# A change to a kernel

A Trainium2 kernel in raw Bass. Each change is traced through the code before it is run; then its result is given, and at the end why.

## The inputs

From the reference program:

~~~python
D_MODEL = 1024
BATCH = 1
SEQ = 256
DEPTH = 2
DEC_BATCH = 8
DEC_SEQ = 8
PAST_LEN = 2048
PAGE_SIZE = 128
GM_WIDTH = 1024
GM_GROUPS = 4
GM_GROUP_DIM = GM_WIDTH // GM_GROUPS
GM_CHUNK = 128
HG_HEADS = 8
HG_DK = 128
HG_DV = 128
HG_WIDTH = HG_HEADS * HG_DK
HG_CHUNK = 64
D_FF = 2816
N_EXPERTS = 8
TOP_K = 2
D_FF_EXPERT = 2816
N_DENSE = (DEPTH + 1) // 2
N_MOE = DEPTH // 2
IN_COLS = 2 * GM_WIDTH + 4 * HG_WIDTH + 2 * D_MODEL
EPS = 1e-6
kernel_name = "hybrid_gmlp_hgrn2_decoder_step"
_drawn_inputs = setup_inputs
def setup_inputs(seed: int = 0) -> dict:
    key = jax.random.key(seed)
    ks = jax.random.split(key, 40)
    nrm = lambda k, shape, s: jax.random.normal(k, shape, jnp.float32) * s
    d = D_MODEL
    return {
        "x_prompt": nrm(ks[0], (BATCH, SEQ, d), 1.0),
        "x_sample": nrm(ks[1], (DEC_BATCH, DEC_SEQ, d), 1.0),
        "c_prompt": nrm(ks[2], (BATCH, d), 1.0),
        "c_sample": nrm(ks[3], (DEC_BATCH, d), 1.0),
        "state_hgrn": nrm(ks[4], (DEPTH, DEC_BATCH, HG_HEADS, HG_DK, HG_DV), 0.5),
        "w_in": nrm(ks[5], (DEPTH, d, IN_COLS), d ** -0.5),
        "gm_ln_w": 1.0 + nrm(ks[6], (DEPTH, GM_WIDTH), 0.02),
        "gm_ln_b": nrm(ks[7], (DEPTH, GM_WIDTH), 0.02),
        "gm_ws": nrm(ks[8], (DEPTH, GM_GROUPS, GM_CHUNK, GM_CHUNK), GM_CHUNK ** -0.5),
        "gm_bs": 1.0 + nrm(ks[9], (DEPTH, GM_GROUPS, GM_CHUNK), 0.02),
        "hg_lb_raw": nrm(ks[10], (DEPTH, HG_WIDTH), 0.5),
        "hg_norm_w": 1.0 + nrm(ks[11], (DEPTH, HG_DV), 0.02),
        "w_branch_a": nrm(ks[12], (DEPTH, GM_WIDTH, d), GM_WIDTH ** -0.5),
        "w_branch_b": nrm(ks[13], (DEPTH, HG_WIDTH, d), HG_WIDTH ** -0.5),
        "w_out": nrm(ks[14], (DEPTH, d, d), d ** -0.5),
        "w_ada": nrm(ks[15], (DEPTH, d, 6 * d), 0.5 * d ** -0.5),
        "b_ada": nrm(ks[16], (DEPTH, 6 * d), 0.02),
        "norm_pre_mix": 1.0 + nrm(ks[17], (DEPTH, d), 0.02),
        "norm_post_mix": 1.0 + nrm(ks[18], (DEPTH, d), 0.02),
        "norm_pre_ffn": 1.0 + nrm(ks[19], (DEPTH, d), 0.02),
        "norm_post_ffn": 1.0 + nrm(ks[20], (DEPTH, d), 0.02),
        "w_ffn_gate": nrm(ks[21], (N_DENSE, d, D_FF), d ** -0.5),
        "w_ffn_up": nrm(ks[22], (N_DENSE, d, D_FF), d ** -0.5),
        "w_ffn_down": nrm(ks[23], (N_DENSE, D_FF, d), D_FF ** -0.5),
        "w_router": nrm(ks[24], (N_MOE, d, N_EXPERTS), d ** -0.5),
        "b_router": nrm(ks[25], (N_MOE, N_EXPERTS), 0.01),
        "w_exp_gate": nrm(ks[26], (N_MOE, N_EXPERTS, d, D_FF_EXPERT), d ** -0.5),
        "w_exp_up": nrm(ks[27], (N_MOE, N_EXPERTS, d, D_FF_EXPERT), d ** -0.5),
        "w_exp_down": nrm(ks[28], (N_MOE, N_EXPERTS, D_FF_EXPERT, d), D_FF_EXPERT ** -0.5),
    }
def setup_inputs(seed=0):
    import zlib
    import numpy as np
    out = dict(_drawn_inputs(seed))
    spreads = {}
    factors = {'gm_ln_w': 7.736,
     'gm_ln_b': 8.885,
     'gm_bs': 10.394,
     'hg_norm_w': 3.793,
     'norm_post_mix': 2.731,
     'norm_post_ffn': 3.095,
     'b_router': 2.852}
    for name, (base, spread) in spreads.items():
        noise = np.random.default_rng([zlib.crc32(name.encode()), seed]).standard_normal(out[name].shape)
        drawn = base * np.exp(spread * noise) if base else spread * noise
        out[name] = __import__('jax').numpy.asarray(drawn.astype(out[name].dtype))
    for name, factor in factors.items():
        out[name] = (out[name] * factor).astype(out[name].dtype)
    return out
~~~

## The kernel

This version passes the check below. Parts that the changes do not touch are left out, as marked.

~~~python
from contextlib import ExitStack
import numpy as np
import concourse.bass as bass
from concourse import mybir
F32 = mybir.dt.float32
F32R = mybir.dt.float32r
I32 = mybir.dt.int32
U8 = mybir.dt.uint8
U32 = mybir.dt.uint32
ALU = mybir.AluOpType
ACT = mybir.ActivationFunctionType
AX = mybir.AxisListType
P = 128
D = 1024
KD = D // P
TP = 256
NS, LS = 8, 8
TS = NS * LS
T = TP + TS
SEQS = 1 + NS
TT = 3
HEADS = 8
G4 = 4
FF = 2816
KF = FF // P
NE = 8
DEPTH = 2
EPS = 1e-6
CW = 256
# ... lines 30 to 37 left out
TQ = T // 4
# ... lines 39 to 65 left out
PARTS = ["f", "q", "v", "i", "u", "g", "A", "ga", "gb", "B", "O"]
COL = {"u": 0, "v": 1024, "q": 2048, "f": 3072, "i": 4096, "g": 5120, "ga": 6144, "gb": 7168}
RIDES = {("ga", 0): [(0, "o", 0), (9, "norm", 0)],
         ("ga", 1): [(0, "o", 1), (4, "within", 0), (9, "norm", 1)],
         ("ga", 2): [(0, "o", 2), (4, "read", 0), (9, "norm", 2), (9, "back", 0), (12, "step", 0), (14, "step", 1)],
         ("ga", 3): [(0, "o", 3), (4, "read", 1), (9, "back", 1), (12, "step", 2), (14, "step", 3), (15, "norm", 3)],
         ("gb", 0): [(0, "read", 2), (2, "read", 3), (5, "back", 2), (7, "back", 3),
                     (8, "step", 4), (10, "step", 5), (12, "step", 6), (14, "step", 7)],
         ("gb", 1): [(0, "read", 4), (2, "read", 5), (5, "back", 4), (7, "back", 5),
# ... lines 75 to 81 stand in the diff
LASTS = {"o": 4, "within": 4, "read": 1, "back": 1, "step": 2, "norm": 1, "spread": 1}
BASE = {}
GU_BASE, DOWN_BASE = 44, 66
for _l in range(DEPTH):
# ... lines 86 to 94 left out
RAW_UNITS, HI_UNITS = 9, 5
# ... lines 96 to 116 left out
UNITS, PLACE, ENDS, ROWS_AT, TURN_AT = weight_units()
# ... lines 118 to 126 left out
    kind, what = UNITS[n]
    return 2 * CW if kind == "weight" and DOWN_BASE <= what[0] < DOWN_BASE + 4 and what[1] == 5 else UW
C_ID, C_IOTA, C_TRI, C_UPPER, C_SEQ, C_IOTA8, C_N = 0, 128, 256, 384, 512, 520, 528
# ... lines 130 to 149 left out
class Seen:
    def __init__(self, eng):
        self.eng, self.n = eng, {}
    def next(self, sem):
        self.n[id(sem)] = self.n.get(id(sem), 0) + 1
        self.eng.wait_ge(sem, self.n[id(sem)])
# ... lines 156 to 159 left out
    def step(self, ins, sem):
        ins.then_inc(sem, 1)
        self.next(sem)
def build(nc, a, out):
    ctx = ExitStack()
    with ctx:
        sems = {}
        def sem(name):
            if name not in sems:
                sems[name] = ctx.enter_context(nc.semaphore(name))
            return sems[name]
        low = (nc.sbuf_base + 31) // 32 * 32
        def at(name, shape, dt, offset):
            return nc.alloc_sbuf_tensor_at(name, shape, dt, offset=low + offset, align_bytes=16)
# ... lines 174 to 178 left out
        O_F = O_H2 + 2 * HLB
        O_Q = O_F + 12288
        O_K = O_Q + 10240
        O_I = O_K + 10240
        O_V = O_I + 12288
# ... lines 184 to 188 left out
        SC = at("sc", [P, 2560], F32, RING + 57344)
# ... lines 190 to 210 left out
        OSQ = at("osq", [P, 512], F32, O_F + 2048)
        OS = at("os", [P, HEADS, TS], F32, O_F + 4096)
        HT = at("ht", [P, KD, T], F32, O_Q)
# ... lines 214 to 219 left out
        GS = at("gs", [P, KD, T], F32, O_V)
# ... lines 221 to 248 left out
        SW = at("sw", [P, 1], F32, O_R + 304)
# ... lines 250 to 265 left out
        CNT = at("cnt", [P, 8, NE], F32, R0 + 864)
# ... lines 267 to 272 left out
        XI = at("xi", [1, 8], I32, R0 + 1824)
        XF = at("xf", [P, 8], F32, R0 + 1856)
        o = O_M
        CF = at("cf", [P, C_N], F32, o)
# ... lines 277 to 283 stand in the diff
        MOD = at("mod", [P, ADA_SLOTS * KD, SEQS], F32, o + 3648)
        ROWS = at("rows", [P, CW], F32, o + 5952)
        VEC = at("vec", [P, 2, P], F32, o + 7104)
        RST = at("rst", [P, 512], F32, o + 8416)
        KM = at("km", [P, HEADS, P], F32, o + 8416)
        WSTR = at("wstr", [P, G4, P], F32, o + 16096)
        RSTD = at("rstd", [P, 512], F32, o + 10464)
        AM = at("am", [P, KD, SEQS], F32, o + 12512)
# ... lines 292 to 294 left out
        BP = at("bp", [P, HEADS, 2], F32, o + 13024)
# ... lines 296 to 305 left out
        PS = ctx.enter_context(nc.psum_tensor("ps", [P, 8, 512], F32))
        ident = CF[:, C_ID:C_ID + P]
        wide = {}
        for l in range(DEPTH):
            for p in PARTS:
                src = {"A": a["w_branch_a"], "B": a["w_branch_b"], "O": a["w_out"]}.get(p, a["w_in"])
# ... lines 312 to 321 left out
        aux_in, aux_out = sem("aux_in"), sem("aux_out")
        sq_made, sq_used, ms_made, std_made = sem("sq_made"), sem("sq_used"), sem("ms_made"), sem("std_made")
        dve_step = sem("dve_step")
# ... lines 325 to 345 left out
        def square_slot(n):
            return T1[:, n % 4 // 2, n % 2, :]
        mark = {}
        block = ctx.enter_context(nc.Block())
        @block.sync
        def _(sp):
# ... lines 352 to 355 left out
            def load_unit(n):
                kind, what = UNITS[n]
                if kind == "ada":
                    g, k = what
                    l, part = ADA_GROUPS[g]
                    src = ada_src[l][:, k:k + 1, part * D:(part + 1) * D]
                else:
                    c, part = what
                    if GU_BASE <= c < DOWN_BASE:
                        i, j = (c - GU_BASE) // 2, (c - GU_BASE) % 2
                        src = (gate_src, up_src)[j][:, 4 * part:4 * part + 4, i * CW:(i + 1) * CW]
                    elif DOWN_BASE <= c < DOWN_BASE + 4:
                        k = c - DOWN_BASE
                        src = down_src[:, 4 * part:min(4 * part + 4, KF), k * CW:(k + 1) * CW]
                    else:
# ... lines 371 to 373 left out
                        src = w[:, 4 * part:4 * part + 4, c0 + k * CW:c0 + (k + 1) * CW]
                if n >= RAW_UNITS:
                    sp.wait_ge(unit_used, n - RAW_UNITS + 1)
                sp.dma_start(RAW[:, n % RAW_UNITS, 0:unit_columns(n)].rearrange("p (k n) -> p k n", k=src.shape[1]),
                             src).then_inc(raw_in[n % RAW_UNITS], 16)
            last = (ENDS[BASE[0, "gb"] + 3], ENDS[DOWN_BASE - 1], ENDS[BASE[1, "gb"] + 3])
            for n in range(len(UNITS)):
                load_unit(n)
                for s in range(3):
                    first = last[s] + RAW_UNITS - 1
                    if n == first and s != 1:
                        sp.wait_ge(sem("on_made"), s // 2 + 1)
# ... lines 386 to 388 left out
            def load_job(job, e, first=False):
# ... lines 390 to 392 left out
                for n in range(PAIRS):
                    if not (first and n < RAW_RING):
                        sp.wait_ge(m_used, job * PAIRS + (n - RAW_RING + 1))
                    for j in range(2):
                        if n < GPAIRS:
                            (c0, w), k = GROUPS[n // KD], n % KD
                            src = (g, u)[j][:, k:k + 1, c0:c0 + 2 * w]
                        else:
                            w, kf = 512, 2 * (n - GPAIRS) + j
                            src = d[:, kf:kf + 1, :]
                        sp.dma_start(MRAW[:, n % RAW_RING, 2 * w * j:2 * w * (j + 1)].unsqueeze(1),
                                     src).then_inc(m_raw[n % RAW_RING], 16)
                    if first and n == RAW_RING - 1:
                        for i, t in enumerate(HM_TILES):
                            rows = P if t < 2 else TS
                            sp.wait_ge(sem("hm0_out"), i + 1)
                            sp.wait_ge(sem("hm1_out"), i + 1)
                            sp.dma_start(HD[1 + P * t:1 + P * t + rows, :], HMF[0:rows, t, :]).then_inc(hd_stored, 16)
# ... lines 411 to 430 left out
        def _(dve):
# ... lines 432 to 462 left out
            def aux():
                see.next(aux_in)
                x[0] += 1
                return 4 + (x[0] - 1) % 2
            def st(ins):
                see.step(ins, dve_step)
# ... lines 469 to 481 stand in the diff
                V.reciprocal(RSTD[:, 0:TQ], RST[:, 0:TQ]).then_inc(sem("recip_made"), 1)
                if lows is not None:
                    lo_until(lows)
                see.next(sem("rstd_spread"))
                return PS[:, bank, 0:T]
            def seq(m):
                return m[:, :, 1:SEQS].unsqueeze(3).broadcast_to([P, m.shape[1], NS, LS])
            def samples(t):
                return t[:, :, TP:T].rearrange("p k (s t) -> p k s t", s=NS)
            def over_k(rb, n):
                return rb.unsqueeze(1).broadcast_to([P, n, rb.shape[1]])
            def pre_norm_dve(l, w, shift, scale, parts, with_stats=True, lows=None):
# ... lines 494 to 496 left out
                dve.wait_ge(ada_made, max(made_group(l, shift), made_group(l, scale)))
# ... lines 498 to 510 left out
                def low_samples(h):
                    ks = slice(4 * h, 4 * h + 4)
                    see.next(sem("h_hi"))
                    V.tensor_tensor(v3(parts[1])[:, ks, TP:T], ht[:, ks, TP:T],
                                    v3(parts[0])[:, ks, TP:T].bitcast(F32), ALU.subtract)
                def low(d):
                    dve.wait_ge(sem("xr_made"), made[d])
                    see.next(sem("h_hi"))
# ... lines 519 to 535 left out
                mark["hs"] = see.n[id(sem("hs_made"))]
# ... lines 537 to 552 left out
            def post_norm_dve(c=None):
                rb = rstd_dve(4)
                made = []
                for q in range(5):
                    s, p = slice(2 * q, 2 * q + 2), slice(2 * q - 2, 2 * q)
                    if q == 3 and c is not None:
                        dve.wait_ge(psum_out, c + 1)
                        dve.wait_ge(dve_step, gated_samples(3))
# ... lines 561 to 563 left out
                    if q:
                        dve.wait_ge(dve_step, made[q - 1])
# ... lines 566 to 583 left out
            V.tensor_copy(VEC[:, 1, 0:82], PS[:, b, P:P + 82]).then_inc(aux_out, 1)
# ... lines 585 to 624 left out
            for l in range(DEPTH):
# ... lines 626 to 640 left out
                def scores(level, units):
                    for k in range(units):
                        b = aux()
                        if k < 4:
                            src = PS[:, b, :].rearrange("p (h t) -> p h t", h=4)
                            dst = SC[:, k * 512:(k + 1) * 512].rearrange("p (h t) -> p h t", h=4)
# ... lines 647 to 653 left out
                def level_scores(n):
                    m = LEVELS[n]
                    for k in range(2):
                        b = aux()
                        src = PS[:, b, :].rearrange("p (h t b i) -> p t h b i", h=4, t=2, i=m)
                        for t in range(2):
                            u = 2 * t + k
                            dst = SC[:, u * 512:(u + 1) * 512].rearrange("p (h b two i) -> p h b two i", h=4, two=2, i=m)
# ... lines 662 to 666 left out
                    if m < LS:
                        b = aux()
                        src = PS[0:TS, b, :].rearrange("p (h b two i) -> p h b two i", h=8, two=2, i=m)
                        dst = SC[0:TS, 2048:2560].rearrange("p (h b two i) -> p h b two i", h=8, two=2, i=m)
# ... lines 671 to 674 left out
                def level(n):
# ... lines 676 to 684 left out
                    for c0, size, first in ((0, P, 0), (P, P, 1), (TP, TS, 0))[:3 if m < LS else 2]:
# ... lines 686 to 688 left out
                        shape = [P, HEADS, size // (2 * m), m]
# ... lines 690 to 707 left out
                def both_halves(c, j, dst):
                    see.next(sem("low_moved"))
                    V.tensor_tensor(dst, TSUM[:, j, :], PS[0:TS, 2 * j + 1, 0:CW], ALU.add).then_inc(psum_out, 1)
                dve.wait_ge(psum_out, BASE[l, "q"] + 4)
                see.next(sem("sc_zero"))
                if l == 0:
                    dve.wait_ge(sem("mask_made"), 1)
                for k in range(4):
# ... lines 716 to 723 left out
                    if k == 0:
                        see.step(V.tensor_tensor(QQ[:, :, :], QQ[:, :, :], FG[:, :, :], ALU.mult), sem("level_made"))
# ... lines 726 to 732 left out
                for k in range(4):
# ... lines 734 to 736 left out
                    if k == 0:
# ... lines 738 to 745 left out
                        V.tensor_scalar(MV[:, :, 2:3], MV[:, :, 1:2], EPS, None, ALU.add).then_inc(sem("var_made"), 1)
                    if k == 1:
# ... lines 748 to 751 left out
                        see.next(sem("vstd_made"))
# ... lines 753 to 774 left out
                for k in range(4):
                    c = BASE[l, "u"] + k
                    dve.wait_ge(psum_out, c + 1)
                    if k:
                        see.next(sem("a_lo"))
                    see.next(sem("mixed"))
                    see.step(V.tensor_tensor(T2[:, :, :], T1[:, 0], PS[:, 4:6, 0:T], ALU.mult), sem("a_made"))
                    see.next(sem("a_hi"))
# ... lines 783 to 789 left out
                see.next(sem("a_lo"))
# ... lines 791 to 797 left out
                for k in range(4):
# ... lines 799 to 807 left out
                    if k == 1:
                        for n in range(2):
                            b = aux()
# ... lines 811 to 813 left out
                    if k == 2:
                        for n in range(2):
                            b = aux()
                            for h in range(4):
                                ins = V.scalar_tensor_tensor(ST[:, 1, 4 * n + h, :], ST[:, 0, 4 * n + h, :],
                                                             BP[:, 4 * n + h, 1:2], PS[:, b, h * P:(h + 1) * P],
                                                             ALU.mult, ALU.add)
                            ins.then_inc(aux_out, 1)
# ... lines 822 to 832 stand in the diff
                        mark["o", l, n] = x[0]
                        dve.wait_ge(sq_made, nsq[0] + n + 1)
                        V.scalar_tensor_tensor(HT[:, 2 * n:2 * n + 2, 0:TP], PS[:, b, :].rearrange("p (h t) -> p h t", h=2),
                                               VEC[:, 1, 80 + l:81 + l], GS[:, 2 * n:2 * n + 2, 0:TP],
                                               ALU.mult, ALU.mult).then_inc(aux_out, 1)
                    elif what == "within":
                        b = aux()
                        V.tensor_copy(OS[:, :, :], PS[:, b, :].rearrange("p (h t) -> p h t", h=HEADS))\
                            .then_inc(aux_out, 1)
                        dve.wait_ge(aux_out, x[0])
                    elif what == "read":
                        b = aux()
                        V.tensor_copy(RD[:, n % 2, :], PS[:, b, 0:2 * P]).then_inc(aux_out, 1)
                        mark["rd", l, n] = x[0]
                    elif what == "back":
                        b = aux()
                        part = OS[:, :, n * LS:(n + 1) * LS]
                        back = PS[:, b, 0:2 * P].rearrange("p (h t) -> p h t", h=HEADS)
                        V.tensor_tensor(part, part, back[:, :, n % 4 * LS:(n % 4 + 1) * LS], ALU.add).then_inc(aux_out, 1)
                        mark["read", l, n] = x[0]
                    elif what == "step":
                        s, (old, _) = n // 2, state(n // 2)
                        b = aux()
                        dve.wait_ge(sem("scaled"), 16 * l + n + 1)
                        part = old[:, 4 * (n % 2):4 * (n % 2) + 4, :]
# ... lines 858 to 863 stand in the diff
                        V.tensor_tensor(h, h, PS[:, b, :].rearrange("p (h t) -> p h t", h=2), ALU.mult)\
                            .then_inc(aux_out, 1)
                        mark["spread", l, n] = x[0]
# ... lines 867 to 876 stand in the diff
                        ride(what, n)
                    after(c)
                    dve.wait_ge(psum_out, c + 1)
                    see.step(V.tensor_tensor(SA[:, 2 * k:2 * k + 2, :], SA[:, 2 * k:2 * k + 2, :], T1[:, 1],
                                             ALU.mult), sem("ga_used"))
                for k in range(4):
                    c = BASE[l, "gb"] + k
                    for _, what, n in RIDES["gb", k]:
                        ride(what, n)
                    if k < 3:
                        after(c)
                for d in range(0, KD, 2):
# ... lines 889 to 894 stand in the diff
                    if k < 3:
                        after(c)
                    dve.wait_ge(psum_out, c)
# ... lines 898 to 901 left out
                    see.step(V.tensor_tensor(SA[:, 2 * k:2 * k + 2, :], SA[:, 2 * k:2 * k + 2, :], T2[:, :, :],
                                             ALU.add), sem("merged"))
                    see.next(sem("merged_hi"))
# ... lines 905 to 953 left out
            def picked(src):
                see.step(V.tensor_copy(IW[:, :], src), sem("iw_made"))
# ... lines 956 to 965 left out
            see.next(sem("lg_in"))
# ... lines 967 to 981 left out
            see.step(V.memset(SEL[TS:P, 2, :], 0.0), sem("sel_made"))
# ... lines 983 to 987 left out
            see.next(sem("top_exp"))
# ... lines 989 to 994 left out
            see.next(sem("pos_in"))
# ... lines 996 to 1033 left out
            def owners():
                n = [P, EXTRA, NE]
                first, end = CNT[:, 4:5, :].broadcast_to(n), CNT[:, 5:6, :].broadcast_to(n)
# ... lines 1037 to 1141 left out
        def _(act):
            see = Seen(act)
            A = nc.scalar
# ... lines 1145 to 1154 left out
            def rows_done(at_):
                if at_ in ROWS_AT and ROWS_AT[at_][1] == KD - 2:
                    act.wait_ge(unit_used, ROWS_AT[at_][2] + 2)
# ... lines 1158 to 1160 left out
                rows_done((c, 1))
            nsq = [0]
            def square(src):
                if nsq[0] >= 4:
# ... lines 1165 to 1173 stand in the diff
            def out_chunk(c, k):
                j = k % 2
                if k == 3:
                    A.activation(ROOT1[:, :], ONES[:, 0:1], ACT.Sqrt)
# ... lines 1178 to 1182 left out
                else:
                    see.next(sem("gate_made"))
                    root_quarters()
                    for m in range(2):
                        A.activation(SA[:, 2 * k + m, 0:TP], PS[:, 2 * j + m, 0:TP], ACT.Copy,
                                     scale=AM[:, 2 * k + m, 0:1])
# ... lines 1189 to 1200 left out
            def pre_norm_act(l, shift, parts):
                sh = mod_tile(l, shift)
                for d in range(KD):
                    if parts is not None and d % 4 == 0:
                        see.next(sem("hs_made"))
                        A.activation(v3(parts)[:, d:d + 4, TP:T], HT[:, d:d + 4, TP:T], ACT.Copy)\
                            .then_inc(sem("h_hi"), 1)
                    see.next(sem("xr_made"))
# ... lines 1209 to 1232 left out
            see.next(sem("lb_shifted"))
            A.activation(LT[:, 0:2, :], LT[:, 0:2, :], ACT.Exp).then_inc(sem("lb_exp"), 1)
            rows_copy(1)
            for i in range(4):
                if i < 2:
                    hi_until(i + 1)
                see.next(sem("hs_made"))
                A.activation(v3(H1H)[:, 2 * i:2 * i + 2, TP:T], HT[:, 2 * i:2 * i + 2, TP:T], ACT.Copy)\
                    .then_inc(sem("h_hi"), 1)
                for d in range(2 * i, 2 * i + 2):
                    see.next(sem("xr_made"))
                    A.activation(v3(H1H)[:, d, 0:TP], HT[:, d, 0:TP], ACT.Identity,
                                 bias=MOD[:, mod_tile(0, SH1) + d, 0:1]).then_inc(sem("h_hi"), 1)
            hi_until(HI_UNITS)
            for l in range(DEPTH):
# ... lines 1248 to 1252 left out
                def plain(dst, func, scale=1.0):
                    def one(c, j, n):
                        act.wait_ge(unit_used, ENDS[c])
                        A.activation(dst[:, 2 * n:2 * n + 2, :], banks(j), func, scale=scale).then_inc(psum_out, 1)
# ... lines 1257 to 1263 left out
                def mixed_tiles(n):
                    m = LEVELS[n]
                    act.wait_ge(sem("level_made"), 8 * l + n + 1)
                    for t in range(2):
                        src, dst = (x_.rearrange("p h (b two i) -> p h b two i", two=2, i=m)[:, :, :, t]
# ... lines 1269 to 1271 left out
                def token_major(dst, func):
                    def one(c, j, n):
# ... lines 1274 to 1279 left out
                        if func is ACT.Gelu:
                            act.wait_ge(psum_out, c + 1)
                            A.activation(dst[0:TS, 2, s], TSUM[:, j, :], func).then_inc(sem("v_made"), 1)
# ... lines 1283 to 1289 left out
                for k in range(4):
                    c = BASE[l, "i"] + k
                    token_major(IT, ACT.Copy)(c, k % 2, k)
                    if k == 0:
                        see.next(sem("var_made"))
                        A.activation(MV[:, :, 2:3], MV[:, :, 2:3], ACT.Sqrt).then_inc(sem("vstd_made"), 1)
# ... lines 1296 to 1314 left out
                def o_square(src):
                    act.wait_ge(sq_used, nsq[0])
                    A.activation(OSQ[:, :], src, ACT.Square).then_inc(sq_made, 1)
                    nsq[0] += 1
                def alone(n):
                    if n >= 3:
                        act.wait_ge(aux_out, mark["st", l, n - 3])
                    A.activation(IM[:, n % 3, :], IT[:, 2, 512 * (n % 2):512 * (n % 2) + 512], ACT.Copy,
                                 scale=CF[:, C_SEQ + n // 2:C_SEQ + n // 2 + 1]).then_inc(sem("im_made"), 1)
                act.wait_ge(sem("it_zero"), l + 1)
                act.wait_ge(psum_out, BASE[l, "i"] + 4)
                for k in range(4):
# ... lines 1327 to 1329 left out
                        alone(2 * k - 3)
                    act.wait_ge(aux_in, mark["o", l, k])
                    act.wait_ge(sq_used, nsq[0])
                    A.activation(OSQ[:, :], PS[:, 4 + (mark["o", l, k] - 1) % 2, :], ACT.Square)\
# ... lines 1334 to 1340 stand in the diff
                    hi_next(c)
                for k in range(4):
                    c, j = BASE[l, "gb"] + k, k % 2
                    for n in ((4, 5, 6, 7), (8, 9, 10, 11), (12, 13), (14, 15))[k]:
                        alone(n)
                    if k == 2:
# ... lines 1347 to 1353 stand in the diff
                        act.wait_ge(aux_out, mark["spread", l, 3])
                        for d in range(0, KD, 2):
                            A.activation(v3(H1H)[:, d:d + 2, :], HT[:, d:d + 2, :], ACT.Copy).then_inc(sem("h_hi"), 1)
# ... lines 1357 to 1407 left out
            see.next(sem("top_made"))
# ... lines 1409 to 1415 left out
            def job_act(job):
                A.activation(SPARE[:, 0:1], ONES[:, 0:1], ACT.Silu)
                for p in range(PAIRS):
# ... lines 1419 to 1424 left out
                    if p == PAIRS - 1:
                        act.wait_ge(m_used, job * PAIRS + PAIRS)
                        for h in range(2):
                            A.activation(YEH[:, 512 * h:512 * h + 512], PS[:, DOWN_BANKS[h], :], ACT.Copy,
                                         scale=SW[:, 0:1]).then_inc(y_hi, 1)
# ... lines 1430 to 1457 left out
        def _(pool):
            see = Seen(pool)
            small = sem("small_in")
            pool.dma_start(CF[:, :], a["const_f"]).then_inc(small, 16)
# ... lines 1462 to 1467 left out
            pool.memset(ONES[:, :], 1.0).then_inc(sem("ones_set"), 1)
            see.step(pool.memset(MARK[:, :], 0.0), sem("mark_zero"))
            pool.memset(MARK[:, 3:4], 1.0).then_inc(sem("mark_set"), 1)
            pool.memset(EPST[:, :], EPS).then_inc(sem("eps_set"), 1)
# ... lines 1472 to 1477 left out
            see.next(sem("mask_made"))
            for l in range(DEPTH):
# ... lines 1480 to 1487 left out
                see.next(sem("wsrs_zero"))
# ... lines 1489 to 1493 left out
                see.step(pool.memset(BGS[:, :], 0.0), sem("bs_zero"))
# ... lines 1495 to 1501 left out
                see.step(pool.memset(IT[TS:P, 2, :], 0.0), sem("it_zero"))
# ... lines 1503 to 1507 left out
                see.next(sem("v_ready"))
                pool.dma_start(out["v"][l].rearrange("s t d -> (s t) d"), VT[0:TS, 2, :]).then_inc(sem("v_stored"), 16)
                pool.wait_ge(sem("level_made"), 8 * l + 2)
                see.step(pool.memset(KTM[TS:P, 2, :], 0.0), sem("ktm_zero"))
                def load_state(s):
# ... lines 1513 to 1517 left out
                    elif s == 3:
                        pool.wait_ge(aux_out, mark["o", l, 3])
# ... lines 1520 to 1523 left out
                pool.wait_ge(aux_out, mark["s2", l])
# ... lines 1525 to 1527 left out
                for s in range(NS):
                    t, place = state(s)
                    pool.wait_ge(aux_out, mark["rd", l, s])
# ... lines 1531 to 1537 left out
                    pool.wait_ge(aux_out, mark["st", l, 2 * s + 1])
# ... lines 1539 to 1543 left out
            for t in (YEH, PTS, YEL):
                see.step(pool.memset(t[:, :].bitcast(F32), 0.0), sem("pool_step"))
# ... lines 1546 to 1559 left out
        def _(pe):
            M = nc.tensor
            x = [0]
            counts = {"norms": 0, "sq": 0, "spread": 0}
            def aux():
                if x[0] >= 2:
# ... lines 1566 to 1585 stand in the diff
                pe.wait_ge(sem("recip_made"), counts["spread"])
                for c in range(4):
                    ins = M.matmul(PS[:, bank, c * TQ:(c + 1) * TQ],
                                   CF[:, C_ID + 32 * c:C_ID + 32 * c + 1].broadcast_to([P, P]), RSTD[:, 0:TQ],
# ... lines 1590 to 1602 stand in the diff
            def stats(tiles=range(KD)):
                for k in tiles:
                    stat(k == 0, k == KD - 1)
            def rows(src, k, bank):
                for c in range(4):
                    ins = M.matmul(PS[32 * c:32 * c + SEQS, bank, 0:CW], CSF[:, k, :], src[:, c * CW:(c + 1) * CW],
                                   start=(k == 0), stop=(k == KD - 1), skip_group_check=True)
                return ins
            def rows_unit(u, k, bank):
                pe.wait_ge(raw_in[u % RAW_UNITS], 16 * (u // RAW_UNITS + 1))
                rows(RAW[:, u % RAW_UNITS, :], k, bank).then_inc(unit_used, 1)
# ... lines 1614 to 1671 left out
            def tokens(parts, l):
                def one(c, j, n):
# ... lines 1674 to 1677 left out
                    for part in range(2):
# ... lines 1679 to 1686 left out
                        for k in range(4 * part, 4 * part + 4):
                            M.matmul(place(2), both(k), w[0][:, k % 4 * CW:(k % 4 + 1) * CW], start=(k == 0), stop=False,
                                     skip_group_check=True)
# ... lines 1690 to 1744 left out
            for l in range(DEPTH):
# ... lines 1746 to 1810 left out
                for k in range(4):
# ... lines 1812 to 1819 left out
                    for m in range(2):
# ... lines 1821 to 1823 left out
                        M.matmul(o_[:, 0:T], ONESR[32 * g:32 * g + 2, :], BGSR[32 * g:32 * g + 2, :], start=True, stop=False,
                                 skip_group_check=True)
                        M.matmul(o_[:, 0:P], VT[:, 0, s], WST[:, g, :], start=False, stop=False, skip_group_check=True)
                        M.matmul(o_[:, P:TP], VT[:, 1, s], WSTR[:, g, :], start=False, stop=False, skip_group_check=True)
                        ins = M.matmul(o_[:, TP:T], VT[0:TS, 2, s], WSS[:, g, :], start=False, stop=True,
                                       skip_group_check=True)
# ... lines 1830 to 1864 left out
                def ride(what, n, at_):
                    b = 4 + (x[0] - 1) % 2
                    if what == "o":
                        h, t = 2 * n + at_ // 2, at_ % 2
                        s, q = slice(h * P, (h + 1) * P), (h % 4) * P
                        o_ = PS[:, b, (at_ // 2) * TP + t * P:(at_ // 2) * TP + (t + 1) * P]
                        u0 = (2 * t + h // 4) * 512 + q
                        ins = M.matmul(o_, IT[:, t, s], SC[:, u0:u0 + P], start=True, stop=(t == 0))
                        if t:
                            ins = M.matmul(o_, ST[:, 0, h, :], QQ[:, h, P:TP], start=False, stop=True)
                    elif what == "within":
                        for h in range(2 * at_, 2 * at_ + 2):
                            ins = M.matmul(PS[:, b, h * TS:(h + 1) * TS], IT[:, 2, h * P:(h + 1) * P],
                                           SC[:, 2048 + h * TS:2048 + (h + 1) * TS], start=True, stop=True)
                    elif what == "read":
                        t0 = TP + 4 * LS * (n // 4)
                        for h in range(HEADS):
                            q = 32 * (h % 4)
                            ins = M.matmul(PS[q:q + 32, b, h // 4 * P:(h // 4 + 1) * P], QQ[:, h, t0:t0 + 4 * LS],
                                           state(n)[0][:, h, :], start=True, stop=True)
                        read_at[n] = x[0]
                    elif what == "back":
# ... lines 1887 to 1894 stand in the diff
                            ins = M.matmul(PS[:, b, h * P:(h + 1) * P], KTM[:, 2, q:q + P],
                                           IM[:, n % 3, h * P:(h + 1) * P], start=True, stop=True)
                    if at_ == LASTS[what] - 1:
                        ins.then_inc(aux_in, 1)
# ... lines 1899 to 1908 stand in the diff
                                    if what == "within":
                                        pe.wait_ge(sem("it_zero"), l + 1)
                                    if what == "read":
                                        pe.wait_ge(sem(f"st_in{state(n)[1]}"), 16 * (2 * l + n // 4 + 1))
                                    if what == "back":
                                        pe.wait_ge(aux_out, read_at[n])
# ... lines 1915 to 1921 stand in the diff
                pe.wait_ge(sem("ktm_zero"), l + 1)
                for part in ("ga", "gb"):
# ... lines 1924 to 1929 stand in the diff
                        channels(H1, l, lambda d: pe.wait_ge(sem("o_lo"), 4 * l + d // 2 + 1), BY_K)(c, 0, k)
                    else:
                        channels(H1, l)(c, k % 2, k)
# ... lines 1933 to 2002 left out
            for d in range(KD):
                pe.wait_ge(sem("hs_made"), mark["hs"] - 1 + d // 4)
# ... lines 2005 to 2021 left out
            for e in range(TT):
                ins = M.matmul(PS[:, 1, 8 * e + 8:32].rearrange("p (t e) -> p t e", e=NE), ONES[:, :],
                               SEL[:, e:e + 1, :].broadcast_to([P, TT - e, NE]), start=False, stop=(e == TT - 1),
                               skip_group_check=True)
# ... lines 2026 to 2177 left out
~~~

## The check

Each version is built for the chip and then run in the instruction-level simulator with its race detector on. The run must end, and the outputs must be finite and agree with the reference within bounds. A version can fail by a data race, a semaphore race, a deadlock, NaN or inf, wrong values, a read of memory that it has not written, or a refusal by the build. The simulator fills memory that was never written with NaN and refuses most reads of bytes that still belong to an earlier tile.

## Change 1, to the kernel above

~~~diff
--- before.py
+++ after.py
@@ -75,7 +75,7 @@
                      (8, "step", 8), (10, "step", 9), (12, "step", 10), (14, "step", 11)],
          ("gb", 2): [(0, "read", 6), (2, "read", 7), (5, "back", 6), (7, "back", 7), (8, "spread", 0), (9, "spread", 1),
                      (10, "step", 12), (12, "step", 13), (14, "spread", 2), (15, "spread", 3)],
-         ("gb", 3): [(1, "norm", 4), (6, "step", 14), (10, "step", 15)]}
+         ("gb", 3): [(1, "norm", 4), (6, "spread", 4)]}
 BY_M = [(m, k) for ks in (range(4), range(4, 8)) for m in range(2) for k in ks]
 BY_K = [(m, k) for k in range(8) for m in range(2)]
 ENDS_LAST = [(m, k) for ks in (range(4), range(4, 6), range(6, 8)) for m in range(2) for k in ks]
@@ -277,7 +277,7 @@
         CSF = at("csf", [P, KD, SEQS], F32, o + 7952)
         ROOT1 = at("root1", [P, 1], F32, o + 8288)
         EPST = at("epst", [P, 1], F32, o + 8304)
-        MARK = at("mark", [P, 7], F32, o + 8320)
+        MARK = at("mark", [P, 35], F32, o + 18656)
         CM = at("cm", [P, 8, P], U8, o + 2112)
         ONESR = at("ones", [P, P], F32R, o + 3136)
         ONES = ONESR[:, :].bitcast(F32)
@@ -469,13 +469,10 @@
             def v3(t):
                 return t[:, 0:KD * T].rearrange("p (k t) -> p k t", k=KD)
             nsq = [0]
-            def stats_dve(n, size, tiles, rows=P):
+            def heads_rstd(tiles):
                 nsq[0] += tiles
-                dve.wait_ge(sq_used, nsq[0])
-                V.tensor_scalar(RST[0:rows, 0:n], PS[0:rows, 6, 0:n], 1.0 / size, EPS, ALU.mult, ALU.add)\
-                    .then_inc(ms_made, 1)
                 see.next(std_made)
-                see.step(V.reciprocal(RSTD[0:rows, 0:n], RST[0:rows, 0:n]), dve_step if rows == P else sem("heads_rstd"))
+                V.reciprocal(RSTD[:, 0:P], RST[:, 0:P]).then_inc(sem("heads_rstd"), 1)
             def rstd_dve(bank, lows=None):
                 nsq[0] += KD
                 see.next(std_made)
@@ -822,11 +819,6 @@
                         dve.wait_ge(aux_out, x[0])
                         mark["s2", l] = x[0]
                     after(c)
-                def o_norm(dst, src, g):
-                    stats_dve(512, P, 1)
-                    st(V.tensor_tensor(dst, src, RSTD[:, :].rearrange("p (h t) -> p h t", h=dst.shape[1]), ALU.mult))
-                    see.step(V.scalar_tensor_tensor(dst, dst, VEC[:, 1, 80 + l:81 + l], g, ALU.mult, ALU.mult),
-                             sem("on_made"))
                 def ride(what, n):
                     if what == "o":
                         b = aux()
@@ -858,6 +850,13 @@
                         V.tensor_tensor(part, part, PS[:, b, :].rearrange("p (h v) -> p h v", h=4), ALU.add)\
                             .then_inc(aux_out, 1)
                         mark["st", l, n] = x[0]
+                    elif what == "spread" and n == 4:
+                        b = aux()
+                        h = HT[:, :, TP:T]
+                        see.step(V.tensor_tensor(h, OS[:, :, :], PS[:, b, :].rearrange("p (h t) -> p h t", h=HEADS),
+                                                 ALU.mult), aux_out)
+                        see.step(V.scalar_tensor_tensor(h, h, VEC[:, 1, 80 + l:81 + l], GS[:, :, TP:T],
+                                                        ALU.mult, ALU.mult), sem("on_made"))
                     elif what == "spread":
                         b = aux()
                         h = HT[:, 2 * n:2 * n + 2, 0:TP]
@@ -867,10 +866,10 @@
                     elif n < 3:
                         pass
                     elif n == 3:
-                        stats_dve(512, P, 4, 4)
+                        heads_rstd(4)
                     else:
                         dve.wait_ge(aux_out, mark["read", l, NS - 1])
-                        o_norm(HT[:, :, TP:T], OS[:, :, :], GS[:, :, TP:T])
+                        heads_rstd(1)
                 for k in range(4):
                     c = BASE[l, "ga"] + k
                     for _, what, n in RIDES["ga", k]:
@@ -889,6 +888,8 @@
                     see.next(sem("h_hi"))
                     V.tensor_tensor(v3(H1L)[:, d:d + 2, :], HT[:, d:d + 2, :], v3(H1H)[:, d:d + 2, :].bitcast(F32),
                                     ALU.subtract).then_inc(sem("o_lo"), 1)
+                for n in (14, 15):
+                    ride("step", n)
                 after(c)
                 for k in range(4):
                     c, j = BASE[l, "B"] + k, k % 2
@@ -1165,9 +1166,9 @@
                     act.wait_ge(sq_used, nsq[0] - 3)
                 A.activation(square_slot(nsq[0]), src, ACT.Square).then_inc(sq_made, 1)
                 nsq[0] += 1
-            def root(n, rows=P):
-                see.next(ms_made)
-                A.activation(RST[0:rows, 0:n], RST[0:rows, 0:n], ACT.Sqrt).then_inc(std_made, 1)
+            def root_heads():
+                act.wait_ge(sq_used, nsq[0])
+                A.activation(RST[:, 0:P], PS[:, 6, 0:P], ACT.Sqrt, bias=EPST[:, 0:1], scale=1.0 / P).then_inc(std_made, 1)
             def root_quarters():
                 act.wait_ge(sq_used, nsq[0])
                 A.activation(RST[:, 0:TQ], PS[:, 6, 0:TQ], ACT.Sqrt, bias=EPST[:, 0:1], scale=1.0 / D).then_inc(std_made, 1)
@@ -1334,7 +1335,7 @@
                         .then_inc(sq_made, 1)
                     nsq[0] += 1
                     if k == 3:
-                        root(512, 4)
+                        root_heads()
                     act.wait_ge(unit_used, ENDS[c])
                     act.wait_ge(sem("ga_used"), 4 * l + k)
                     A.activation(T1[:, 1], banks(j), ACT.Sigmoid).then_inc(psum_out, 1)
@@ -1347,7 +1348,7 @@
                         act.wait_ge(aux_out, mark["read", l, NS - 1])
                         o_square(OS[:, :, :].rearrange("p h t -> p (h t)"))
                     if k == 3:
-                        root(512)
+                        root_heads()
                     act.wait_ge(unit_used, ENDS[c])
                     if k == 3:
                         act.wait_ge(sem("on_made"), l + 1)
@@ -1566,20 +1567,17 @@
                     pe.wait_ge(aux_out, x[0] - 1)
                 x[0] += 1
                 return 4 + (x[0] - 1) % 2
-            def stat(first, last, n=T, src=None):
+            def stat(first, last):
                 if first:
                     if counts["norms"]:
                         pe.wait_ge(std_made, counts["norms"])
                     counts["norms"] += 1
                 counts["sq"] += 1
                 pe.wait_ge(sq_made, counts["sq"])
-                if src is not None:
-                    ins = M.matmul(PS[:, 6, 0:n], ONES[:, :], src, start=first, stop=last)
-                else:
-                    for c in range(4):
-                        ins = M.matmul(PS[32 * c:32 * c + 32, 6, 0:TQ], ONES[:, 0:32],
-                                       square_slot(counts["sq"] - 1)[:, c * TQ:(c + 1) * TQ], start=first, stop=last,
-                                       skip_group_check=True)
+                for c in range(4):
+                    ins = M.matmul(PS[32 * c:32 * c + 32, 6, 0:TQ], ONES[:, 0:32],
+                                   square_slot(counts["sq"] - 1)[:, c * TQ:(c + 1) * TQ], start=first, stop=last,
+                                   skip_group_check=True)
                 ins.then_inc(sq_used, 1)
             def spread_rstd(bank):
                 counts["spread"] += 1
@@ -1590,13 +1588,17 @@
                                    start=True, stop=True, skip_group_check=True)
                 ins.then_inc(sem("rstd_spread"), 1)
             def stat_heads(l, n):
-                if n == 0:
+                if n % 4 == 0:
                     pe.wait_ge(std_made, counts["norms"])
                     counts["norms"] += 1
                     pe.wait_ge(sem("mark_set"), 1)
                 counts["sq"] += 1
                 pe.wait_ge(sq_made, counts["sq"])
-                M.matmul(PS[0:4, 6, :], MARK[:, 3 - n:7 - n], OSQ[:, :], start=(n == 0), stop=(n == 3)).then_inc(sq_used, 1)
+                mark_ = MARK[:, 3 - n:35 - n] if n < 4 else ONES[:, 0:32]
+                for c in range(4):
+                    ins = M.matmul(PS[32 * c:32 * c + 32, 6, 0:P], mark_, OSQ[:, c * P:(c + 1) * P], start=(n % 4 == 0),
+                                   stop=(n >= 3), skip_group_check=True)
+                ins.then_inc(sq_used, 1)
             def warm(n, bank):
                 for _ in range(n):
                     M.matmul(PS[:, bank, 0:T], ONES[:, :], CF[:, 0:T], start=True, stop=True)
@@ -1887,8 +1889,10 @@
                         for g in range(2):
                             ins = M.transpose(PS[:, b, g * P:(g + 1) * P], RD[:, n % 2, g * P:(g + 1) * P], ident)
                     elif what == "spread":
-                        ins = M.matmul(PS[:, b, :], CF[0:4, C_ID + n:C_ID + n + 1].broadcast_to([4, P]), RSTD[0:4, :],
-                                       start=True, stop=True)
+                        for c in range(4):
+                            at_row = C_ID + 32 * c + n % 4
+                            ins = M.matmul(PS[:, b, c * P:(c + 1) * P], CF[:, at_row:at_row + 1].broadcast_to([P, P]),
+                                           RSTD[:, 0:P], start=True, stop=True)
                     else:
                         for h in range(2 * at_, 2 * at_ + 2):
                             q = (4 * (n % 2) + h) * P
@@ -1899,10 +1903,8 @@
                 def riding(part, k):
                     def side(slot):
                         for first, what, n in RIDES[part, k]:
-                            if what == "norm" and slot == first and n < 4:
+                            if what == "norm" and slot == first:
                                 stat_heads(l, n)
-                            elif what == "norm" and slot == first:
-                                stat(True, True, 512, OSQ[:, :])
                             elif what != "norm" and first <= slot < first + LASTS[what]:
                                 if slot == first:
                                     aux()
@@ -1915,7 +1917,7 @@
                                     if what == "step":
                                         pe.wait_ge(sem("im_made"), 16 * l + n + 1)
                                     if what == "spread":
-                                        pe.wait_ge(sem("heads_rstd"), l + 1)
+                                        pe.wait_ge(sem("heads_rstd"), 2 * l + 1 + n // 4)
                                 ride(what, n, slot - first)
                     return side
                 pe.wait_ge(aux_out, x[0])
@@ -1924,6 +1926,11 @@
                     for k in range(4):
                         c = BASE[l, part] + k
                         channels(H1, l, side=riding(part, k))(c, k % 2, k)
+                for n in (14, 15):
+                    aux()
+                    pe.wait_ge(sem("im_made"), 16 * l + n + 1)
+                    for at_ in range(LASTS["step"]):
+                        ride("step", n, at_)
                 for k in range(4):
                     c = BASE[l, "B"] + k
                     if k == 0:
~~~

### Trace

1. The hunks in order.
- RIDES: `("gb", 3)` drops steps 14 and 15 and gains `(6, "spread", 4)`.
- MARK grows from `[P, 7]` to `[P, 35]` and moves to `o + 18656`.
- `stats_dve` becomes `heads_rstd`, with a reciprocal of `RST[:, 0:P]`.
- `o_norm` goes. `ride` gains a branch for `"spread"` with n 4, on HT, OS, an aux bank, `aux_out` and `on_made`. Norms 3 and 4 call `heads_rstd`.
- DVE rides steps 14 and 15 after the H1L subtractions.
- ACT: `root` becomes `root_heads`, which reads PSUM bank 6 and writes RST. `ms_made` is no longer used by the changed lines.
- PE: `stat` loses its `src` form. `stat_heads` writes four 32-row strips of bank 6. "spread" uses four matmuls. The `heads_rstd` threshold becomes `2 * l + 1 + n // 4`. Steps 14 and 15 follow part gb.

2. Does MARK select the right row? `MARK[:, 3 - n:35 - n]` is 32 columns wide. For n=0 it is 3:35 with the one at column 0; for n=3 it is 0:32 with the one at column 3. Square n, chunk c therefore lands on partition 32c+n. `pool.memset(MARK[:, :], 0.0)` fills all 35 columns before the one is set, and PE waits `mark_set`. The new place is bytes 18656 to 18796 from o. WSTR ends at 16096+2048 = 18144. The lines that place any neighbour above that are left out.

3. Does bank 6 accumulate correctly? Each strip c starts on its own quadrant at n=0 and continues for n=1..3. The Trainium skill's page on PSUM gives a zero region of bank by quadrant, so the four starts do not clear each other. At n=4, `ONES[:, 0:32]` has start and stop both true. All 128 rows and 128 columns that `root_heads` reads are written; unused rows hold 0 and give sqrt(EPS), which is finite. The scale 1/128 matches P.

4. Does "spread" deliver the right values? The identity column `32c + n % 4`, broadcast to [P, P], picks row 32c+n of RSTD for columns c*128 to (c+1)*128. For n=4 the row is 32c, which is one of the equal rows. Four disjoint column blocks are each started and stopped, so clearing the bits loses no data. The operands are fp32 in SBUF and the output stays within one bank.

5. Can bank 6, RST or RSTD be overwritten early? ACT waits `sq_used` for all squares before reading bank 6, and PE waits `std_made` before norms 0 and 4. The second RST write in gb 3 follows PE's norm 4. That follows spreads 0..3, which waited `heads_rstd` >= 2l+1, so the first reciprocal is complete. The second reciprocal follows DVE's consumption of spreads 0..3 through `aux_in`, so PE has read the old RSTD. This closes.

6. Counts of `heads_rstd`: norms 3 and 4 give 1 and 2 in layer 0, then 3 and 4 in layer 1. PE asks for 1 (n<4) and 2 (n=4), then 3 and 4. They agree.

7. Is there a cycle in gb 3? ACT made the fifth square at k == 2. PE takes it at slot 1 and increments `sq_used`. ACT's `alone(14)` and `alone(15)` need steps 11 and 12, which sit in gb 1 and gb 2. `root_heads` then increments `std_made`, DVE takes the reciprocal, PE's slot 6 spread proceeds, and DVE makes `on_made`. ACT waits for `on_made` only after that. No cycle appears.

8. Steps 14 and 15: PE issues them after gb, with `aux()` and `im_made` >= 16l+15 and 16l+16. DVE rides them after spread 4, so the aux order is spread 4, 14, 15 on both sides. DVE reaches them through `h_hi`, which ACT gives without needing either step. `LASTS["step"]` is 2, so the second call increments `aux_in`. Their marks are still set in the DVE body, which is traced before the ACT and Pool bodies.

9. The new sample branch has two dependent DVE instructions. The first writes `h = HT[:, :, TP:T]` from OS times PSUM, inside `see.step(..., aux_out)`. The next reads and rewrites h in `V.scalar_tensor_tensor(h, h, ...)`. Does the wait between them cover the first one's completion? `Seen.step` does `ins.then_inc(sem, 1)` and then `self.next(sem)`. `next` waits for its own count, `self.n.get(id(sem), 0) + 1`, not for the number of increments issued so far.

10. Who keeps that count for `aux_out`? The printed increments of `aux_out` are plain `.then_inc(aux_out, 1)`: the VEC copy, "o", "within", "read", "back", "step" and spreads 0..3. None of them calls `see.next`. Where "within" needs its own result it writes `dve.wait_ge(aux_out, x[0])`, using the true total.

11. With numbers, layer 0: by gb 3 the rides alone have given 4 "o", 1 "within", 8 reads, 8 backs, 14 steps and 4 spreads, that is 39 increments on top of the earlier ones. The printed uses leave the `Seen` count at zero, so this wait is for `aux_out >= 1`. In layer 1 it is for 2. Both were met long before the first multiply was issued. Lines 156 to 159 and other DVE lines are left out, but no printed line advances this count.

12. Does anything else separate the pair? The second instruction follows at once, with no instruction between, and its other operands (VEC, GS) bring no wait. The removed `o_norm` used `st`, which is `see.step(ins, dve_step)`, between the same two operations. The Trainium skill's page on VectorE states that its pipeline DRAIN does not make a same-engine read after write safe, and that the tail of a just-written tile can be read stale. Queue order therefore does not close this. The read and write of h race with the first write in both layers.

13. Weighing: the layout, row selection, accumulation, thresholds and slot order hold as far as printed. MARK's neighbours remain unseen. The fault to be met first is the stale-threshold wait on `aux_out`, present on every schedule at the gb 3 ride `"spread"` with n 4. The forecast is that the race detector reports unordered DVE accesses to `HT[:, :, TP:T]`.

Verdict before the run: it fails with a data race (chance of passing: 6 in 100).

### Result

The version failed with a data race.

~~~text
RaceCondition: Single-core race (core 0)
READ(ht_76) without proper synchronization with prior op WRITE(ht_76) which is DVE instruction #329, but this READ is only synchronized with DVE instructions through #328.
Prior Instruction I-2355 : DVE TensorTensor wait:S[aux_in]>=82 out=[dt.float32@ht_76_set+256:[[2560, 128], [320, 8], [1, 64]]] in=[dt.float32@os_75_set:[[512, 128], [1, 512]], dt.float32@ps_set+2560:[[4096, 128], [1, 512]]] op=AluOpType.mult  update:S[aux_out]++1
Current Instruction I-2357 : DVE TensorScalarPtr wait:S[aux_out]>=1 out=[dt.float32@ht_76_set+256:[[2560, 128], [320, 8], [1, 64]]] in=[dt.float32@ht_76_set+256:[[2560, 128], [320, 8], [1, 64]], dt.float32@vec_158_set+208:[[256, 128], [1, 1]], dt.float32@gs_83_set+256:[[2560, 128], [320, 8], [1, 64]]] op0=AluOpType.mult reverse0=False op1=AluOpType.mult reverse1=False apply_transpose=False is_tensor_scalar_addr=False is_scalar_tensor_tensor=True is_tensor_tensor_scan=False negate_second_output=False  update:S[on_made]++1
~~~

## Trying a fix

Steps 9 to 12 found this fault: I-2355 is the multiply into `h` and increments `aux_out`, while I-2357 waits only for `aux_out` >= 1. The repair must wait for `x[0]`, 82 here by the `aux_in` wait, as "within" does. No other printed `see.step` uses `aux_out`.

~~~diff
--- before.py
+++ after.py
@@ -854,6 +854,7 @@
                         b = aux()
                         h = HT[:, :, TP:T]
-                        see.step(V.tensor_tensor(h, OS[:, :, :], PS[:, b, :].rearrange("p (h t) -> p h t", h=HEADS),
-                                                 ALU.mult), aux_out)
+                        V.tensor_tensor(h, OS[:, :, :], PS[:, b, :].rearrange("p (h t) -> p h t", h=HEADS),
+                                        ALU.mult).then_inc(aux_out, 1)
+                        dve.wait_ge(aux_out, x[0])
                         see.step(V.scalar_tensor_tensor(h, h, VEC[:, 1, 80 + l:81 + l], GS[:, :, TP:T],
                                                         ALU.mult, ALU.mult), sem("on_made"))
~~~

`aux()` raises `x[0]` and the `aux_in` count together, and each aux bank gives one `aux_out` increment, so the wait is met exactly when the first multiply completes. Increments are unchanged, so no deadlock should arise. The remaining risk is a fault hidden until now: a neighbour of `MARK` at `o + 18656`, or memory that steps 14 and 15 read later than before. Those placements are left out, but the printed orderings hold, so a pass is likely. Chance of passing: 82 in 100.

The patched version passed the check.

The run confirms the wait on `x[0]`, in both layers, on the simulator; the patched version was not run on a chip. It cures the fault, adds no order beyond the needed one and gives up no part of the change. The forecast's "each aux bank gives one `aux_out` increment" holds per `aux()` call at the rides, and rests elsewhere on left-out lines. No run tested the placement of `MARK` alone.

## Why change 1 failed

The deciding rule is on the Trainium skill's VectorE page: DRAIN does not make a same-engine read after write safe, and the tail of a just-written tile was measured stale on trn2. Before the change, `st` in `o_norm` stood between the same two operations: it waits on `dve_step`. A chip is exposed to the same fault; it was not run there.

The trace in hindsight. The forecast was right. Steps 9 to 12 decided it, with the right pair, threshold and semaphore. Step 10's list of the printed increments of `aux_out` is incomplete: it leaves out the `ins.then_inc(aux_out, 1)` after the `ST` updates at `k == 2`. That one is also plain, so the conclusion stands. Step 10 rested partly on left-out DVE lines, and the message settles that the private count was 0 before this wait. The failing run stopped at layer 0, so the threshold of 2 that step 11 gives for layer 1 has no run behind it. Step 2 left the neighbours of `MARK` open; the patched version keeps that placement and passes in the simulator.

To carry over. When a same-engine dependency is moved to a shared semaphore, compute the wait's actual threshold: a helper that counts only its own waits gives a stale number if other code increments the semaphore directly without a matching `see.next`.
